# A change to a kernel

A Trainium2 kernel in Tile. Each change is traced through the code before it is run; then its result is given, and at the end why.

## The inputs

From the reference program:

~~~python
D_MODEL = 1024
BATCH = 1
SEQ = 512
DEPTH = 2
DA_HEADS = 4
DA_QK_DIM = 64
DA_V_DIM = 2 * DA_QK_DIM
DA_ROT_DIM = DA_QK_DIM // 4
ROPE_THETA = 500000.0
Q_BLOCK = 128
RET_HEADS = 4
RET_QK_DIM = 32
RET_V_DIM = 2 * RET_QK_DIM
RET_THETA = 10000.0
RET_CHUNK = 128
POOL_GROUPS = 4
POOL_DIM = 64
POOL_WINDOWS = (2, 4, 8, 16)
DA_WIDTH = DA_HEADS * DA_V_DIM
RET_WIDTH = RET_HEADS * RET_V_DIM
POOL_WIDTH = POOL_GROUPS * POOL_DIM
MIX_WIDTH = DA_WIDTH + RET_WIDTH + POOL_WIDTH
SPLIT_SIZES = (DA_HEADS * 2 * DA_QK_DIM, DA_HEADS * 2 * DA_QK_DIM, DA_WIDTH,
               RET_HEADS * RET_QK_DIM, RET_HEADS * RET_QK_DIM, RET_WIDTH, RET_WIDTH,
               POOL_WIDTH)
IN_WIDTH = 2560
D_FF = 2816
CONV_WIDTH = 3
EPS = 1e-6
kernel_name = "hymba_style_diffattn_retention_pool_hybrid"
_drawn_inputs = setup_inputs
def setup_inputs(seed: int = 0) -> dict:
    key = jax.random.key(seed)
    ks = jax.random.split(key, 24)
    f32 = jnp.float32
    def nrm(k, shape, scale):
        return jax.random.normal(k, shape, f32) * scale
    def gain(k, shape):
        return 1.0 + 0.05 * jax.random.normal(k, shape, f32)
    L = DEPTH
    return {
        "x": nrm(ks[0], (BATCH, SEQ, D_MODEL), 1.0),
        "norm_mix_pre": gain(ks[1], (L, D_MODEL)),
        "norm_mix_post": gain(ks[2], (L, D_MODEL)),
        "w_in": nrm(ks[3], (L, D_MODEL, IN_WIDTH), D_MODEL ** -0.5),
        "lambda_q1": nrm(ks[4], (L, DA_QK_DIM), 0.1),
        "lambda_k1": nrm(ks[5], (L, DA_QK_DIM), 0.1),
        "lambda_q2": nrm(ks[6], (L, DA_QK_DIM), 0.1),
        "lambda_k2": nrm(ks[7], (L, DA_QK_DIM), 0.1),
        "diff_subln": gain(ks[8], (L, DA_V_DIM)),
        "ret_norm": gain(ks[9], (L, RET_WIDTH)),
        "pool_w": nrm(ks[10], (L, POOL_GROUPS, POOL_DIM, POOL_DIM), POOL_DIM ** -0.5),
        "pool_scale": 0.5 + 0.1 * jax.random.normal(ks[11], (L, POOL_WIDTH), f32),
        "w_out": nrm(ks[12], (L, MIX_WIDTH, D_MODEL), MIX_WIDTH ** -0.5),
        "norm_mlp_pre": gain(ks[13], (L, D_MODEL)),
        "norm_mlp_post": gain(ks[14], (L, D_MODEL)),
        "w_up": nrm(ks[15], (L, D_MODEL, 2 * D_FF), D_MODEL ** -0.5),
        "conv_w": nrm(ks[16], (L, CONV_WIDTH, 2 * D_FF), CONV_WIDTH ** -0.5),
        "conv_b": nrm(ks[17], (L, 2 * D_FF), 0.02),
        "w_down": nrm(ks[18], (L, D_FF, D_MODEL), D_FF ** -0.5),
    }
def setup_inputs(seed=0):
    import zlib
    import numpy as np
    out = dict(_drawn_inputs(seed))
    spreads = {}
    factors = {}
    for name, (base, spread) in spreads.items():
        noise = np.random.default_rng([zlib.crc32(name.encode()), seed]).standard_normal(out[name].shape)
        drawn = base * np.exp(spread * noise) if base else spread * noise
        out[name] = __import__('jax').numpy.asarray(drawn.astype(out[name].dtype))
    for name, factor in factors.items():
        out[name] = (out[name] * factor).astype(out[name].dtype)
    return out
~~~

## The kernel

This version passes the check below. Parts that the changes do not touch are left out, as marked.

~~~python
# ... lines 1 to 6 stand in the diff
from concourse import mybir
from concourse._compat import with_exitstack
F32 = mybir.dt.float32
F32R = mybir.dt.float32r
I32 = mybir.dt.int32
AF = mybir.ActivationFunctionType
# ... lines 13 to 18 stand in the diff
DEPTH = 2
NT = S // P
KC = D // P
# ... lines 22 to 28 left out
NW = 6
NRAW = 3
_CONST_PARTS = [
    ("ident", 128), ("mask", 128), ("decay", 512), ("xi", 128), ("zeta", 4), ("bm", 4),
# ... lines 33 to 40 left out
_PAR_PARTS = [("conv", 44 * 4), ("gmix", 8), ("gmlp", 8), ("subln", 1), ("retn", 2), ("pools", 2), ("pw", 256)]
_PAR_AT = {}
# ... lines 43 to 47 left out
def _constants():
# ... lines 49 to 65 left out
    pos = np.arange(S, dtype=np.float32)
    for name, rot, theta in (("a", 16, 500000.0), ("r", 32, 10000.0)):
# ... lines 68 to 70 left out
        for f, fn in (("cos", np.cos), ("sin", np.sin)):
            t = fn(ang).reshape(NT, P, half).transpose(1, 0, 2)
# ... lines 73 to 80 left out
def tile_trunk(ctx: ExitStack, tc: tile.TileContext, x, win, wout, wup, wdown, gpost, par, lam, const, out):
    nc = tc.nc
    te, ve, se, ge, sy = nc.tensor, nc.vector, nc.scalar, nc.gpsimd, nc.sync
    one = ctx.enter_context(tc.tile_pool(name="one", bufs=1))
    wp = ctx.enter_context(tc.tile_pool(name="wp", bufs=NW))
    rp = ctx.enter_context(tc.tile_pool(name="rp", bufs=NRAW))
    t4p = ctx.enter_context(tc.tile_pool(name="t4p", bufs=2))
# ... lines 88 to 94 stand in the diff
        return f"{s}_{uid[0]}"
    TAGS = {"m": ["m"] * 4, "x": ["s", "s", "b", "o"]}
    BUFS = {"m": 4, "s": 2, "b": 1, "o": 1}
    def bank(tag, shape=(P, 512)):
        return pp.tile(list(shape), F32, tag=tag, name=nm("ps_" + tag), bufs=BUFS[tag])
    ROLES = {"any": list(range(8)), "p0": [0, 1, 2], "p1": [3, 4], "aT": [5, 6], "on": [7]}
    turn = {r: 0 for r in ROLES}
    def t2(role="any", w=512):
        ring = ROLES[role]
        k = ring[turn[role] % len(ring)]
        turn[role] += 1
        return t2p.tile([P, w], F32, tag=f"t2_{k}", name=nm("t2"), padded_shape=[P, 512])
    def t4():
        return t4p.tile([P, D], F32, tag="t4", name=nm("t4"))
    def small(w):
        return sp.tile([P, w], F32, tag="sm", name=nm("sm"), padded_shape=[P, 16])
    def rot_tmp(w):
        return sp.tile([P, w], F32, tag="rt", name=nm("rt"), bufs=2, padded_shape=[P, 256])
    cst = one.tile([P, NCONST], F32, tag="cst", name="cst")
    def C(name):
        lo, hi = _CONST_AT[name]
        return cst[:, lo:hi]
    ident = C("ident")
    xs = one.tile([P, NT, D], F32, tag="xs", name="xs")
    hth = one.tile([P, KC, S], F32R, tag="hth", name="hth")
    htl = one.tile([P, KC, S], F32R, tag="htl", name="htl")
    units = []
    for l in range(DEPTH):
        for s in range(5):
            for j in range(4):
                units.append((win[l, s, j], ("in", l, j)))
        for k in range(KC):
            units.append((wout[l, k], ("out", l, k)))
# ... lines 128 to 134 left out
    state = {"dma": 0, "split": 0, "free": NW, "space": None}
    params = {}
    def load_params(l):
        t = one.tile([P, NPAR], F32, tag="par", name=nm("par"))
        se.dma_start(t, par[l])
        pr = {k: t[:, lo:hi] for k, (lo, hi) in _PAR_AT.items()}
# ... lines 141 to 149 left out
        ve.tensor_tensor(out=lp.rearrange("p (a d) -> p a d", a=2), in0=lv[:, :, 0, :], in1=lv[:, :, 1, :], op=ALU.mult)
# ... lines 151 to 155 left out
        ve.tensor_tensor(out=nl, in0=le[:, 1:2], in1=le[:, 0:1], op=ALU.subtract)
# ... lines 157 to 159 left out
    def emit_dma():
# ... lines 161 to 164 left out
        r = rp.tile([P, D], F32, tag="raw", name=nm("raw"))
        sy.dma_start(r, units[j][0])
        raws[j] = r
    def emit_split():
        j = state["split"]
# ... lines 170 to 172 left out
        if kind == "out" and i >= KC - 3:
            if state["space"] is None:
                return False
            n = 2 * (i - KC + 3)
            h, lo = state["space"][:, n, :], state["space"][:, n + 1, :]
        else:
            if state["free"] == 0:
                return False
            state["free"] -= 1
            h = wp.tile([P, D], F32R, tag="wh", name=nm("wh"))
            lo = wp.tile([P, D], F32R, tag="wl", name=nm("wl"))
        state["split"] += 1
        r = raws.pop(j)
        if kind == "down":
            se.copy(h, r)
            ve.tensor_tensor(out=lo, in0=r, in1=h.bitcast(F32), op=ALU.subtract)
        else:
            pr = params[l]
            if kind == "out":
                cuts = [(0, D, pr["ws"][:, i:i + 1])]
            else:
                g = pr["gmix" if kind == "in" else "gmlp"]
                cuts = [(c * 512, c * 512 + 512, g[:, 2 * i + c:2 * i + c + 1]) for c in range(2)]
            for a, b, sc in cuts:
                se.activation(h[:, a:b], r[:, a:b], AF.Copy, scale=sc)
# ... lines 198 to 249 stand in the diff
        del halves[j]
        kind, l, i = units[j][1]
        if kind != "out" or i < KC - 3:
            pending.append(2)
    def tick():
        for i in range(len(pending)):
            pending[i] -= 1
        while pending and pending[0] <= 0:
# ... lines 258 to 272 stand in the diff
        ve.tensor_scalar(v, ss, inv_n, EPS, op0=ALU.mult, op1=ALU.add)
        ve.tensor_scalar(hv, ss, 0.5 * inv_n, 0.5 * EPS, op0=ALU.mult, op1=ALU.add)
        ve.tensor_scalar(y.bitcast(I32), v.bitcast(I32), -0.5, RSQRT_MAGIC, op0=ALU.mult, op1=ALU.add)
        for _ in range(3):
            if n == 1:
                ve.tensor_scalar(t, y, y, hv, op0=ALU.mult, op1=ALU.mult)
                ve.tensor_scalar(y, t, 1.5, y, op0=ALU.subtract, op1=ALU.mult)
            else:
                ve.tensor_tensor(out=t, in0=y, in1=y, op=ALU.mult)
                ve.tensor_tensor(out=t, in0=t, in1=hv, op=ALU.mult)
                ve.scalar_tensor_tensor(y, t, 1.5, y, op0=ALU.subtract, op1=ALU.mult)
        return y
    def norm_token(t):
        ss = small(1)
        h = t4()
        se.activation(h, xs[:, t, :], AF.Square, accum_out=ss)
        r = rsqrt(ss, 1, 1.0 / D)
        se.activation(h, xs[:, t, :], AF.Copy, scale=r)
        return h
    def transpose_token(t, h, tags):
        for half in range(2):
            b = bank(tags[half])
            for c in range(4):
                kc = half * 4 + c
                te.transpose(b[:, c * P:(c + 1) * P], h[:, kc * P:(kc + 1) * P], ident)
            bv = b.rearrange("p (c q) -> p c q", c=4)
            dh = hth[:, half * 4:half * 4 + 4, t * P:(t + 1) * P]
            se.copy(dh, bv)
            ve.tensor_tensor(out=htl[:, half * 4:half * 4 + 4, t * P:(t + 1) * P], in0=bv, in1=dh.bitcast(F32), op=ALU.subtract)
    def finish_token(t, ys, gp):
        ss = small(2)
        yg = [t2(), t2()]
        for h in range(2):
            scr = t2()
            se.activation(scr, ys[h], AF.Square, accum_out=ss[:, h:h + 1])
        for h in range(2):
            ve.tensor_tensor(out=yg[h], in0=ys[h], in1=gp[:, h * 512:(h + 1) * 512], op=ALU.mult)
        s1 = small(1)
        ve.tensor_tensor(out=s1, in0=ss[:, 0:1], in1=ss[:, 1:2], op=ALU.add)
        r = rsqrt(s1, 1, 1.0 / D)
        for h in range(2):
            xh = xs[:, t, h * 512:(h + 1) * 512]
            ve.scalar_tensor_tensor(xh, yg[h], r, xh, op0=ALU.mult, op1=ALU.add)
    def load_gain(row):
        g = one.tile([P, D], F32, tag="gain", name=nm("gain"))
# ... lines 318 to 326 stand in the diff
            kc = 2 * j + c
            sl = slice(t * P, (t + 1) * P)
            mm3(ps, hth[:, kc, sl], htl[:, kc, sl], wh[:, c * 512:(c + 1) * 512], wl[:, c * 512:(c + 1) * 512],
                start=(kc == 0), stop=(kc == KC - 1))
    def item_feat(ps, j, ft, u, a=0, b=S):
        wh, wl = halves[u]
        for c in range(2):
            kc = 2 * j + c
            sl = slice(c * 512 + ft * P, c * 512 + (ft + 1) * P)
            mm3(ps[:, a:b], wh[:, sl], wl[:, sl], hth[:, kc, a:b], htl[:, kc, a:b], start=(kc == 0), stop=(kc == KC - 1))
    CHUNKS = {0: (1, range(0, 4)), 1: (2, range(4, 6)), 2: (3, range(6, 7)), 3: (4, range(7, 8))}
    def chunk_tiles(which):
        res = {}
        for w in which:
            tg, ks = CHUNKS[w]
            th = one.tile([P, len(ks), S], F32R, tag=f"ch{tg}", name=nm("ch"))
            tl = one.tile([P, len(ks), S], F32R, tag=f"cl{tg}", name=nm("cl"))
            for c, k in enumerate(ks):
                res[k] = (th, tl, c)
# ... lines 346 to 363 stand in the diff
    emit_dma()
    se.dma_start(cst[:, P:], const[:, P:])
    load_params(0)
    emit_dma()
# ... lines 368 to 383 stand in the diff
    q_order = (0, 1, 2, 3)
    for l in range(DEPTH):
        pr = params[l]
        u0 = unit[0]
        U = one.tile([P, 12 * 512], F32, tag="U", name=nm("U"))
        qT = U[:, 0:2048].rearrange("p (h s) -> p h s", h=4)
        kT = U[:, 2048:4096].rearrange("p (h s) -> p h s", h=4)
        vv = U[:, 4096:6144].rearrange("p (t f) -> p t f", t=4)
        vr = one.tile([P, NT, 256], F32, tag="U4", name=nm("vr"))
        sg = one.tile([P, 2, S], F32, tag="gain", name=nm("sg"))
        rtok = [one.tile([P, 2, 256], F32, tag=f"ch{3 + f}", name=nm("rtok")) for f in range(2)]
        pooled = [one.tile([P, S], F32, tag=f"cl{3 + f}", name=nm("pooled")) for f in range(2)]
        mixc = chunk_tiles([0, 1])
        def rope(src, groups, width, half, cos, sin):
            v = src.rearrange("p (g d) -> p g d", d=width)
            rot = v[:, :, 0:2 * half].rearrange("p g (s e) -> p g s e", s=2)
            n = groups * 2 * half
            shp = [P, groups, 2, half]
            ct, st = rot_tmp(n), rot_tmp(n)
            cv = ct.rearrange("p (g s e) -> p g s e", g=groups, s=2)
            sv = st.rearrange("p (g s e) -> p g s e", g=groups, s=2)
            cb = cos.unsqueeze(1).unsqueeze(1).to_broadcast(shp)
            sb = sin.unsqueeze(1).unsqueeze(1).to_broadcast(shp)
            ve.tensor_tensor(out=cv, in0=rot, in1=cb, op=ALU.mult)
            ve.tensor_tensor(out=sv, in0=rot, in1=sb, op=ALU.mult)
            ve.tensor_tensor(out=v[:, :, 0:half], in0=cv[:, :, 0, :], in1=sv[:, :, 1, :], op=ALU.subtract)
            ve.tensor_tensor(out=v[:, :, half:2 * half], in0=cv[:, :, 1, :], in1=sv[:, :, 0, :], op=ALU.add)
        cosa = C("cosa").rearrange("p (t e) -> p t e", t=NT)
# ... lines 412 to 459 stand in the diff
                          rhs=kT[64 * m:64 * m + 64, h, 0:n], start=True, stop=True)
                ve.tensor_tensor(out=sb[:, n - P:n], in0=sb[:, n - P:n], in1=C("mask"), op=ALU.add)
                ve.tensor_reduce(nm2[:, m:m + 1], sb[:, 0:n], axis=AX.X, op=ALU.max, negate=True)
# ... lines 463 to 470 stand in the diff
            ve.tensor_tensor(out=c2, in0=rc[:, 1:2], in1=pr["nlam"], op=ALU.mult)
# ... lines 472 to 478 stand in the diff
            b = bank("b")
            for k in range(i + 1):
                te.transpose(b[:, k * P:(k + 1) * P], a[:, k * P:(k + 1) * P], ident)
# ... lines 482 to 489 stand in the diff
                o_of[i] = bank("o")
            o = o_of[i]
# ... lines 492 to 498 stand in the diff
                ss = small(4)
                ve.tensor_reduce(ss, sq.rearrange("p (h d) -> p h d", h=4), axis=AX.X, op=ALU.add)
                r = rsqrt(ss, 4, 1.0 / P)
                on = t2("on")
# ... lines 503 to 511 stand in the diff
            dh = th[:, 0:n, i * P:(i + 1) * P]
            se.copy(dh, bv)
            ve.tensor_tensor(out=tl[:, 0:n, i * P:(i + 1) * P], in0=bv, in1=dh.bitcast(F32), op=ALU.subtract)
        def unit_e(i):
# ... lines 516 to 527 stand in the diff
        def ret_1(c):
            tok = rtok[c // 2][:, c % 2, :]
            b = bank("b")
            te.transpose(b[:, 0:P], tok[:, 0:P], ident)
            te.transpose(b[:, P:2 * P], tok[:, P:2 * P], ident)
            w = t4()
            qe, kq, kz = w[:, 0:512], w[:, 512:768], w[:, 768:896]
            ge.memset(qe, 0.0)
            zeta = C("zeta").unsqueeze(2).to_broadcast([P, 4, 32])
            ve.tensor_tensor(out=kz.rearrange("p (h d) -> p h d", h=4), in0=tok[:, 128:256].rearrange("p (h d) -> p h d", h=4), in1=zeta, op=ALU.mult)
            for h in range(4):
                sl = slice(32 * h, 32 * h + 32)
                se.copy(qe[sl, h * P:(h + 1) * P], b[sl, 0:P])
# ... lines 541 to 558 stand in the diff
            if c > 0:
                te.matmul(b[:, 0:256], lhsT=kq[:, P:2 * P], rhs=st_bd[0], start=True, stop=False, skip_group_check=True)
# ... lines 561 to 578 stand in the diff
            ve.tensor_reduce(mu, ob, axis=AX.X, op=ALU.add)
            ve.tensor_scalar(mu, mu, 1.0 / 64, None, op0=ALU.mult)
# ... lines 581 to 588 stand in the diff
            ve.tensor_reduce(ss, sq.rearrange("p (h d) -> p h d", h=4), axis=AX.X, op=ALU.add)
# ... lines 590 to 612 stand in the diff
            def window(dst, src, lag, sl=slice(0, P)):
                ve.tensor_copy(dst[sl, 0:lag], src[sl, 0:lag])
                ve.tensor_tensor(out=dst[sl, lag:S], in0=src[sl, lag:S], in1=src[sl, 0:S - lag], op=ALU.add)
            window(a, u, 1)
            if f == 1:
                window(b2, a, 2)
                window(a, b2, 4)
            window(b2, a, 8 if f else 2, slice(64, 128))
            fx = C("fix").rearrange("p (f e) -> p f e", f=2)
# ... lines 622 to 669 stand in the diff
                banks[s, t] = bank("m")
            u = u0 + 4 * s + j
            (item_feat if s == 4 else item_tok)(banks[s, t], j, t, u)
            if rel:
# ... lines 674 to 688 stand in the diff
                if t not in ys:
# ... lines 690 to 699 stand in the diff
                if hook is not None:
# ... lines 701 to 735 stand in the diff
        conv = pr["conv"].rearrange("p (f c) -> p f c", c=4)
        U2 = one.tile([P, 12, S], F32, tag="U", name=nm("U2"))
        U3 = one.tile([P, 2, S], F32, tag="U4", name=nm("U3"))
        def act32(k):
            return U2[:, k - KC, :] if k < KC + 12 else U3[:, k - KC - 12, :]
        slots = chunk_tiles(range(4))
        gates = {}
        def conv_f(ps, f):
            acc = t2()
            se.activation(acc, ps, AF.Identity, bias=conv[:, f, 3:4], scale=conv[:, f, 2:3])
            ve.scalar_tensor_tensor(acc[:, 1:S], ps[:, 0:S - 1], conv[:, f, 1:2], acc[:, 1:S], op0=ALU.mult, op1=ALU.add)
            ve.scalar_tensor_tensor(acc[:, 2:S], ps[:, 0:S - 2], conv[:, f, 0:1], acc[:, 2:S], op0=ALU.mult, op1=ALU.add)
            return acc
        def up_done(ps, g, ft):
            if ft < 2:
# ... lines 751 to 757 stand in the diff
                gt = gates.pop(k)
                if k < KC:
                    ve.tensor_tensor(out=acc, in0=acc, in1=gt, op=ALU.mult)
                    ah, al, c = slots[k]
                    se.copy(ah[:, c, :], acc)
# ... lines 763 to 769 stand in the diff
            bks = {}
            def up_item(j, ft, a, b, rel, done_):
                if ft not in bks:
                    bks[ft] = bank(tags[ft])
                item_feat(bks[ft], j, ft, u0 + 4 * g + j, a, b)
                if rel:
                    release(u0 + 4 * g + j)
                if done_:
                    up_done(bks[ft], g, ft)
# ... lines 779 to 786 stand in the diff
        split_at = set()
        def prep_act(k):
            if k in slots or k >= NFF:
                return
            dst = (hth, htl, k - KC) if k < 2 * KC else slots[k - 2 * KC]
# ... lines 792 to 798 stand in the diff
                split_at.add(k)
                prep_act(KC + 2 * (k - 2))
                prep_act(KC + 2 * (k - 2) + 1)
# ... lines 802 to 804 left out
        q_order = (2, 3, 0, 1)
        plan = [(k, t) for pair in ((0, 1), (2, 3)) for k in range(2) for t in pair]
# ... lines 807 to 813 stand in the diff
    import concourse.bacc as _bacc
    import concourse.tile as _tile
    from concourse import mybir as _mybir
    from concourse.bass_utils import run_bass_kernel_spmd as _run
    a = {k: _np.asarray(v) for k, v in inputs.items()}
    L = DEPTH
# ... lines 820 to 822 left out
    pw = _np.zeros((L, P, 256), _np.float32)
    for g in range(4):
        r, f = g % 2, g // 2
        pw[:, 64 * r:64 * r + 64, 128 * f + 64 * r:128 * f + 64 * r + 64] = a["pool_w"][:, g]
    lam = _np.concatenate([a["lambda_q1"], a["lambda_k1"], a["lambda_q2"], a["lambda_k2"]], axis=-1)
    par = _np.concatenate([
        conv, cols(a["norm_mix_pre"]), cols(a["norm_mlp_pre"]), a["diff_subln"][:, :, None],
        cols(a["ret_norm"]), cols(a["pool_scale"]), pw], axis=-1)
    win = a["w_in"].reshape(L, 4, 2, P, 5, 512).transpose(0, 4, 1, 3, 2, 5).reshape(L, 5, 4, P, D)
    wup = a["w_up"].reshape(L, 4, 2, P, 2, NG, 256).transpose(0, 5, 1, 3, 2, 4, 6).reshape(L, NG, 4, P, D)
    gpost = _np.stack([a["norm_mix_post"], a["norm_mlp_post"]], axis=1).reshape(2 * L, D)
    feed = {
        "x": a["x"].reshape(S, D), "win": win, "wout": a["w_out"].reshape(L, KC, P, D), "wup": wup,
        "wdown": a["w_down"].reshape(L, NFF, P, D), "gpost": gpost, "par": par, "lam": lam, "cst": _constants(),
# ... lines 837 to 839 left out
    for name, v in feed.items():
        v = _np.ascontiguousarray(v)
        arrays[f"in_{name}"] = v
        args.append(nc.dram_tensor(f"in_{name}", v.shape, _mybir.dt.from_np(v.dtype), kind="ExternalInput").ap())
    args.append(nc.dram_tensor("out_0", (S, D), _mybir.dt.float32, kind="ExternalOutput").ap())
# ... lines 845 to 848 left out
~~~

## The check

Each version is built for the chip and then run in the instruction-level simulator with its race detector on. The run must end, and the outputs must be finite and agree with the reference within bounds. A version can fail by a data race, a semaphore race, a deadlock, NaN or inf, wrong values, a read of memory that it has not written, or a refusal by the build. The simulator fills memory that was never written with NaN and refuses most reads of bytes that still belong to an earlier tile. Tile gives a tile its slot at its first write; tiles of one tag take their slots in the order in which the code first writes them, while other ready work may be reordered; a deadlock over slots is found when the kernel is built. The race detector takes semaphore waits and drains, with what follows from them, as order. Queue order serves between TensorE's matmuls and transposes, except in the row-tile case below; on another engine it does not order a compute instruction's write after an earlier compute instruction's read, whatever the distance. It also counts as data races, when nothing orders them, two engines on one PSUM bank and 32-partition quadrant, reads included; two matmuls from different row tiles of one tiling mode into one bank and quadrant; and two Pool instructions in which different Q7 cores both read or both write the same 16 partitions, the cores being counted from each operand's start partition. A wait on an engine's compute instruction covers its earlier compute instructions. Most reads of SBUF or PSUM bytes last written under another tensor's name are refused, padding included.

## Change 1, to the kernel above

~~~diff
--- before.py
+++ after.py
@@ -1,6 +1,6 @@
 import math
 from collections import deque
-from contextlib import ExitStack
+from contextlib import ExitStack, contextmanager
 import numpy as np
 import concourse.bass as bass
 import concourse.tile as tile
@@ -13,6 +13,7 @@
 ALU = mybir.AluOpType
 AX = mybir.AxisListType
 PSUM = bass.MemoryType.PSUM
+ORDER = mybir.DependencyInfo(mybir.DependencyClass.NoSync, mybir.DependencyReason.SCHED_ONLY)
 P = 128
 D = 1024
 S = 512
@@ -88,7 +89,6 @@
     t2p = ctx.enter_context(tc.tile_pool(name="t2p", bufs=1))
     sp = ctx.enter_context(tc.tile_pool(name="sp", bufs=12))
     pp = ctx.enter_context(tc.tile_pool(name="pp", bufs=1, space=PSUM))
-    pass
     uid = [0]
     def nm(s):
         uid[0] += 1
@@ -198,52 +198,7 @@
                 ve.scalar_tensor_tensor(lo[:, a:b], r[:, a:b], sc, h[:, a:b].bitcast(F32), op0=ALU.mult, op1=ALU.subtract)
         halves[j] = (h, lo)
         emit_dma()
-        chain(clk["p"], A(D), V(D))
         return True
-    clk = {"p": 0.0, "v": 0.0, "s": 0.0}
-    done = {}
-    tasks = []
-    bank_free = {"s": [0.0, 0.0], "b": [0.0], "o": [0.0]}
-    def on_pe(cost, *needs):
-        clk["p"] = max([clk["p"]] + [done[k] for k in needs]) + cost
-        return clk["p"]
-    def chain(t, *ops):
-        for e, c in ops:
-            t = clk[e] = max(clk[e], t + 0.1) + c
-        return t
-    def V(n, small=0):
-        return ("v", 0.2 + n / 960.0 + 0.2 * small)
-    def A(n):
-        return ("s", 0.25 + n / 1400.0)
-    class Task:
-        def __init__(self, key, fn, needs=(), banks=()):
-            self.key, self.fn, self.needs, self.banks = key, fn, list(needs), banks
-        def ready(self):
-            if not all(k in done for k in self.needs):
-                return False
-            t = max([done[k] for k in self.needs] + [sorted(bank_free[b])[n - 1] for b, n in self.banks] + [0.0])
-            return t <= clk["p"]
-        def emit(self):
-            tasks.remove(self)
-            for k in self.needs:
-                force(k)
-            for b, n in self.banks:
-                clk["p"] = max(clk["p"], sorted(bank_free[b])[n - 1])
-            on_pe(0.0, *self.needs)
-            self.fn()
-            assert self.key in done, self.key
-    def frees(b, t):
-        r = bank_free[b]
-        r[r.index(min(r))] = t
-    def force(key):
-        if key not in done:
-            next(t for t in tasks if t.key == key).emit()
-    def side():
-        while True:
-            t = next((t for t in tasks if t.ready()), None)
-            if t is None:
-                return
-            t.emit()
     pending = deque()
     def release(j):
         assert j in halves
@@ -258,15 +213,28 @@
             pending.popleft()
             state["free"] += 1
         emit_split()
-    def main(cost, fn, u, needs=()):
-        side()
-        for k in needs:
-            force(k)
+    STEP = 200
+    clock = [10 * STEP]
+    @contextmanager
+    def at(p):
+        old = tc.cur_priority
+        tc.cur_priority = int(p)
+        yield
+        tc.cur_priority = old
+    line = []
+    def mm(*a, **k):
+        r = te.matmul(*a, **k)
+        if line:
+            tc.add_manual_dep(r.ins, line[-1].ins.name, ORDER, reason="order of main groups")
+        line.append(r)
+        return r
+    def main(fn, u):
         while u not in halves:
             assert emit_split()
-        on_pe(cost, *needs)
-        fn()
-        tick()
+        with at(clock[0]):
+            fn()
+            tick()
+        clock[0] += STEP
     def rsqrt(ss, n, inv_n):
         w = small(4 * n)
         v, hv, y, t = (w[:, i * n:(i + 1) * n] for i in range(4))
@@ -318,9 +286,9 @@
         se.dma_start(g, gpost[row:row + 1, :].to_broadcast([P, D]))
         return g
     def mm3(ps, lh, ll, rh, rl, start, stop):
-        te.matmul(ps, lhsT=lh, rhs=rh, start=start, stop=False)
-        te.matmul(ps, lhsT=lh, rhs=rl, start=False, stop=False)
-        te.matmul(ps, lhsT=ll, rhs=rh, start=False, stop=stop)
+        mm(ps, lhsT=lh, rhs=rh, start=start, stop=False)
+        mm(ps, lhsT=lh, rhs=rl, start=False, stop=False)
+        mm(ps, lhsT=ll, rhs=rh, start=False, stop=stop)
     def item_tok(ps, j, t, u):
         wh, wl = halves[u]
         for c in range(2):
@@ -346,18 +314,6 @@
         return res
     def load_x(t):
         se.dma_start(xs[:, t, :], x[t * P:(t + 1) * P, :])
-    h_tiles = {}
-    def start_token(t):
-        h_tiles[t] = norm_token(t)
-        done["h", t] = 0.0
-    def transpose_task(key, t, tags):
-        def fn():
-            transpose_token(t, h_tiles.pop(t), tags)
-            done[key] = chain(on_pe(0.9), A(512), V(512), V(512))
-            for tg in tags:
-                if tg in bank_free:
-                    frees(tg, done[key])
-        tasks.insert(0, Task(key, fn, [("h", t)], [(b, tags.count(b)) for b in sorted(set(tags)) if b in bank_free]))
     se.dma_start(cst[:, 0:P], const[:, 0:P])
     load_x(0)
     load_x(1)
@@ -368,16 +324,12 @@
     emit_dma()
     load_x(2)
     load_x(3)
-    start_token(0)
-    start_token(1)
     for t in range(2):
-        transpose_task(("hT", 0, t), t, (("s", "s"), ("b", "o"))[t])
-        force(("hT", 0, t))
+        transpose_token(t, norm_token(t), (("s", "s"), ("b", "o"))[t])
     emit_split()
     emit_split()
     for t in (2, 3):
-        start_token(t)
-        transpose_task(("hT", 0, t), t, (("s", "s"), ("b", "o"))[t - 2])
+        transpose_token(t, norm_token(t), (("s", "s"), ("b", "o"))[t - 2])
     for _ in range(NW - 2):
         emit_split()
     unit = [0]
@@ -412,48 +364,35 @@
         sina = C("sina").rearrange("p (t e) -> p t e", t=NT)
         cosr = C("cosr").rearrange("p (t e) -> p t e", t=NT)
         sinr = C("sinr").rearrange("p (t e) -> p t e", t=NT)
-        toks = deque()
-        def qk_done(ps, t, dst, scale, key):
-            while len(toks) >= 2:
-                force(toks.popleft())
+        def qk_done(ps, t, dst, scale):
             tok = t4()[:, 0:512]
             se.copy(tok, ps)
             rope(tok, 8, 64, 8, cosa[:, t, :], sina[:, t, :])
-            done["rope", key] = chain(clk["p"], A(512), V(128), V(128), V(64), V(64))
-            def tr():
+            with at(task_p - STEP):
                 b = bank("b")
                 for h in range(4):
                     te.transpose(b[:, h * P:(h + 1) * P], tok[:, h * P:(h + 1) * P], ident)
                 se.activation(dst[:, :, t * P:(t + 1) * P], b.rearrange("p (h q) -> p h q", h=4), AF.Copy, scale=scale)
-                done[key] = chain(on_pe(0.44), A(512))
-                frees("b", done[key])
-            tasks.insert(0, Task(key, tr, [("rope", key)], [("b", 1)]))
-            toks.append(key)
         def v_done(ps, t):
             se.copy(vv[:, t, :], ps)
-            done["v", l, t] = chain(clk["p"], A(512))
         def r_done(ps, t):
             tok = rtok[t // 2][:, t % 2, :]
             se.copy(tok, ps[:, 0:256])
             se.copy(vr[:, t, :], ps[:, 256:512])
             rope(tok, 8, 32, 16, cosr[:, t, :], sinr[:, t, :])
-            done["r", l, t] = chain(clk["p"], A(256), A(256), V(256), V(256), V(128), V(128))
         def gu_done(ps, ft):
             if ft < 2:
-                th = t2("p1")
-                se.activation(th, ps, AF.Tanh, scale=0.5)
-                ve.scalar_tensor_tensor(sg[:, ft, :], th, 1.0, ps, op0=ALU.add, op1=ALU.mult)
-                done["gu", l, ft] = chain(clk["p"], A(512), V(512))
+                se.activation(sg[:, ft, :], ps, AF.Tanh, scale=0.5)
+                ve.scalar_tensor_tensor(sg[:, ft, :], sg[:, ft, :], 1.0, ps, op0=ALU.add, op1=ALU.mult)
             else:
                 se.copy(pooled[ft - 2], ps)
-                done["gu", l, ft] = chain(clk["p"], A(512))
         pa, aT_of, o_of = {}, {}, {}
+        busy = []
         def unit_a(h, i):
             n = (i + 1) * P
             nm2 = small(2)
             sm2 = small(2)
             ptiles = []
-            t0 = t1 = 0.0
             for m in range(2):
                 sb = bank("s")
                 te.matmul(sb[:, 0:n], lhsT=qT[64 * m:64 * m + 64, h, i * P:(i + 1) * P],
@@ -463,8 +402,6 @@
                 p = t2(f"p{m}")
                 se.activation(p[:, 0:n], sb[:, 0:n], AF.Exp, bias=nm2[:, m:m + 1], accum_out=sm2[:, m:m + 1])
                 ptiles.append(p)
-                t1 = chain(on_pe(n / 597.0), V(128), V(n), A(n + 140))
-                frees("s", t1)
             rc = small(2)
             ve.reciprocal(rc, sm2)
             c2 = small(1)
@@ -472,7 +409,6 @@
             se.activation(ptiles[1][:, 0:n], ptiles[1][:, 0:n], AF.Copy, scale=c2)
             ve.scalar_tensor_tensor(ptiles[0][:, 0:n], ptiles[0][:, 0:n], rc[:, 0:1], ptiles[1][:, 0:n], op0=ALU.mult, op1=ALU.add)
             pa[h, i] = ptiles[0]
-            done["A", l, h, i] = chain(t1, V(0), V(0), A(n), V(n))
         def unit_b(h, i):
             n = (i + 1) * P
             a = pa.pop((h, i))
@@ -482,8 +418,6 @@
             aT = t2("aT")
             se.copy(aT[:, 0:n], b[:, 0:n])
             aT_of[h, i] = aT
-            done["B", l, h, i] = chain(on_pe(0.11 * (i + 1)), A(n))
-            frees("b", done["B", l, h, i])
         def unit_c(h, i):
             aT = aT_of.pop((h, i))
             if h == 0:
@@ -492,7 +426,6 @@
             for k in range(i + 1):
                 te.matmul(o[:, h * P:(h + 1) * P], lhsT=aT[:, k * P:(k + 1) * P], rhs=vv[:, k, h * P:(h + 1) * P],
                           start=(k == 0), stop=(k == i))
-            t = on_pe(0.22 * (i + 1))
             if h == 3:
                 sq = t2("p1")
                 se.activation(sq, o, AF.Square)
@@ -503,9 +436,6 @@
                 ve.tensor_tensor(out=on.rearrange("p (h d) -> p h d", h=4), in0=o.rearrange("p (h d) -> p h d", h=4),
                                  in1=r.unsqueeze(2).to_broadcast([P, 4, P]), op=ALU.mult)
                 o_of[i] = on
-                t = chain(t, A(512), V(512), V(0, 12), V(512))
-                frees("o", t)
-            done["C", l, h, i] = t
         def to_mix(b, kc0, n, i):
             bv = b[:, 0:n * P].rearrange("p (c q) -> p c q", c=n)
             th, tl, _ = mixc[kc0]
@@ -516,12 +446,9 @@
             on = o_of.pop(i)
             b = bank("b")
             for h in range(4):
-                te.transpose(b[:, h * P:(h + 1) * P], on[:, h * P:(h + 1) * P], ident)
+                r = te.transpose(b[:, h * P:(h + 1) * P], on[:, h * P:(h + 1) * P], ident)
+            busy.append(r)
             to_mix(b, 0, 4, i)
-            done["E", l, i] = chain(on_pe(0.44), A(512), V(512))
-            frees("b", done["E", l, i])
-            if i == NT - 1:
-                state["space"] = one.tile([P, 6, D], F32R, tag="U", name=nm("U_w"))
         ret = {}
         st_bd = [None]
         on_of = {}
@@ -541,18 +468,11 @@
             ve.tensor_copy(kq[:, 0:P], b[:, P:2 * P])
             ve.tensor_tensor(out=kq[:, P:2 * P], in0=b[:, 0:P], in1=C("xi"), op=ALU.mult)
             ret[c] = (qe, kq, kz)
-            t = on_pe(0.22)
-            tv = chain(t, V(128), V(128), V(128))
-            t = max(tv, chain(t, A(0), A(0), A(0), A(0)))
-            done["R1", l, c] = t
-            frees("b", t)
         def ret_2(c):
             qe, kq, kz = ret[c]
             b = bank("b")
             te.matmul(b, lhsT=kq[:, 0:P], rhs=qe, start=True, stop=True)
             ve.tensor_tensor(out=qe, in0=b, in1=C("decay"), op=ALU.mult)
-            done["R2", l, c] = chain(on_pe(0.86), V(512))
-            frees("b", done["R2", l, c])
         def ret_3(c):
             ind, kq, kz = ret.pop(c)
             b = bank("b")
@@ -561,18 +481,14 @@
             for h in range(4):
                 te.matmul(b[:, 64 * h:64 * h + 64], lhsT=ind[:, h * P:(h + 1) * P], rhs=vr[:, c, 64 * h:64 * h + 64],
                           start=(c == 0), stop=True, skip_group_check=True)
-            t = on_pe(1.7 + (0.43 if c else 0.0))
             if c < NT - 1:
                 bu = bank("s")
                 te.matmul(bu[:, 0:256], lhsT=kz, rhs=vr[:, c, :], start=True, stop=True)
                 ns = one.tile([P, 256], F32, tag="state", name=nm("state"), bufs=2)
                 bm = C("bm").unsqueeze(2).to_broadcast([P, 4, 64])
                 ve.tensor_tensor(out=ns.rearrange("p (h d) -> p h d", h=4), in0=bu[:, 0:256].rearrange("p (h d) -> p h d", h=4), in1=bm, op=ALU.mult)
-                t = chain(on_pe(0.43), V(256))
-                frees("s", t)
                 if c > 0:
                     ve.scalar_tensor_tensor(ns, st_bd[0], C("cd"), ns, op0=ALU.mult, op1=ALU.add)
-                    t = chain(t, V(256))
                 st_bd[0] = ns
             ob = b[:, 0:256].rearrange("p (h d) -> p h d", h=4)
             mu = small(4)
@@ -581,8 +497,6 @@
             oc = kq
             ov = oc.rearrange("p (h d) -> p h d", h=4)
             ve.tensor_tensor(out=ov, in0=ob, in1=mu.unsqueeze(2).to_broadcast([P, 4, 64]), op=ALU.subtract)
-            t = chain(t, V(256), V(0), V(256))
-            frees("b", t)
             sq = t2("p1", 256)
             se.activation(sq, oc, AF.Square)
             ss = small(4)
@@ -590,23 +504,20 @@
             r = rsqrt(ss, 4, 1.0 / 64)
             ve.tensor_tensor(out=ov, in0=ov, in1=r.unsqueeze(2).to_broadcast([P, 4, 64]), op=ALU.mult)
             on_of[c] = oc
-            done["R3", l, c] = chain(t, A(256), V(256), V(0, 12), V(256))
         def ret_4(c):
             oc = on_of.pop(c)
             b = bank("b")
             for f in range(2):
-                te.transpose(b[:, f * P:(f + 1) * P], oc[:, f * P:(f + 1) * P], ident)
+                r = te.transpose(b[:, f * P:(f + 1) * P], oc[:, f * P:(f + 1) * P], ident)
+            busy.append(r)
             tmp = t2("p1", 256)
             tv = tmp.rearrange("p (f q) -> p f q", f=2)
             sl = slice(c * P, (c + 1) * P)
             ve.tensor_tensor(out=tv, in0=b[:, 0:256].rearrange("p (f q) -> p f q", f=2), in1=sg[:, :, sl], op=ALU.mult)
-            t = chain(on_pe(0.22), V(256))
-            frees("b", t)
             th, tl, _ = mixc[4]
             dh = th[:, :, sl]
             se.copy(dh, tv)
             ve.tensor_tensor(out=tl[:, :, sl], in0=tv, in1=dh.bitcast(F32), op=ALU.subtract)
-            done["R4", l, c] = chain(t, A(256), V(256))
         def pool_f(f):
             u = pooled[f]
             a, b2 = t2("p0"), t2("p0")
@@ -622,48 +533,36 @@
             for sl, w in ((slice(0, 64), a), (slice(64, 128), b2)):
                 ve.tensor_tensor(out=w[sl, 0:16], in0=w[sl, 0:16], in1=fx[sl, f, :], op=ALU.mult)
                 ve.scalar_tensor_tensor(u[sl, :], w[sl, :], C("winv")[sl, f:f + 1], u[sl, :], op0=ALU.mult, op1=ALU.subtract)
-            done["P", l, f] = chain(clk["p"], *([V(512)] * (6 if f else 4)))
         def pool_mm(f):
             b = bank("b")
-            te.matmul(b, lhsT=pr["pw"][:, f * P:(f + 1) * P], rhs=pooled[f], start=True, stop=True)
+            r = te.matmul(b, lhsT=pr["pw"][:, f * P:(f + 1) * P], rhs=pooled[f], start=True, stop=True)
+            busy.append(r)
             mixc.update(chunk_tiles([2 + f]))
             dh, dl, _ = mixc[6 + f]
             se.copy(dh[:, 0, :], b)
             ve.tensor_tensor(out=dl[:, 0, :], in0=b, in1=dh[:, 0, :].bitcast(F32), op=ALU.subtract)
-            done["PM", l, f] = chain(on_pe(0.86), A(512), V(512))
-            frees("b", done["PM", l, f])
-        order = [(h, i) for i in range(NT) for h in range(4)]
-        for n, (h, i) in enumerate(order):
-            if n >= 2:
-                tasks.append(Task(("C", l, *order[n - 2]), lambda a=order[n - 2]: unit_c(*a),
-                                  [("B", l, *order[n - 2])] + [("v", l, t) for t in range(order[n - 2][1] + 1)]
-                                  + ([("C", l, *order[n - 3])] if n >= 3 else [])
-                                  + ([("E", l, order[n - 2][1] - 1)] if order[n - 2][0] == 3 and order[n - 2][1] else []),
-                                  [("o", 1)] if order[n - 2][0] == 0 else []))
-            if n >= 1:
-                tasks.append(Task(("B", l, *order[n - 1]), lambda a=order[n - 1]: unit_b(*a),
-                                  [("A", l, *order[n - 1])] + ([("C", l, *order[n - 3])] if n >= 3 else []), [("b", 1)]))
-            if h == 2 and i > 0:
-                tasks.append(Task(("E", l, i - 1), lambda i=i - 1: unit_e(i), [("C", l, 3, i - 1)], [("b", 1)]))
-            tasks.append(Task(("A", l, h, i), lambda a=(h, i): unit_a(*a),
-                              [(w, l, t) for w in ("tq", "tk") for t in range(i + 1)]
-                              + ([("B", l, *order[n - 3])] if n >= 3 else []) + ([("A", l, *order[n - 1])] if n else []), [("s", 2)]))
-        last = order[-2:]
-        tasks.append(Task(("C", l, *last[0]), lambda: unit_c(*last[0]), [("B", l, *last[0]), ("C", l, 1, 3)]))
-        tasks.append(Task(("B", l, *last[1]), lambda: unit_b(*last[1]), [("A", l, *last[1]), ("C", l, 1, 3)], [("b", 1)]))
-        tasks.append(Task(("C", l, *last[1]), lambda: unit_c(*last[1]), [("B", l, *last[1]), ("C", l, *last[0]), ("E", l, 2)]))
-        tasks.append(Task(("E", l, 3), lambda: unit_e(3), [("C", l, 3, 3)], [("b", 1)]))
-        for c in range(NT):
-            tasks.append(Task(("R4", l, c), lambda c=c: ret_4(c), [("R3", l, c), ("gu", l, 0), ("gu", l, 1)], [("b", 1)]))
-            tasks.append(Task(("R3", l, c), lambda c=c: ret_3(c), [("R2", l, c)] + ([("R3", l, c - 1)] if c else []), [("b", 1), ("s", 1)]))
-            tasks.append(Task(("R2", l, c), lambda c=c: ret_2(c), [("R1", l, c)], [("b", 1)]))
-            tasks.append(Task(("R1", l, c), lambda c=c: ret_1(c), [("r", l, c)] + [("tk", l, t) for t in range(NT)]
-                              + ([("R4", l, c - 2)] if c >= 2 else []), [("b", 1)]))
-        for f in range(2):
-            tasks.append(Task(("PM", l, f), lambda f=f: pool_mm(f), [("P", l, f)] + [("R1", l, c) for c in range(NT)], [("b", 1)]))
-            tasks.append(Task(("P", l, f), lambda f=f: pool_f(f), [("gu", l, 2 + f), ("B", l, 3, 3)]))
-        dones = [lambda ps, t: qk_done(ps, t, qT, 0.125, ("tq", l, t)), lambda ps, t: qk_done(ps, t, kT, 1.0, ("tk", l, t)),
-                 v_done, r_done, gu_done]
+        def attention():
+            for i in range(NT):
+                for h in range(4):
+                    unit_a(h, i)
+                    unit_b(h, i)
+                    unit_c(h, i)
+                unit_e(i)
+        def retention(c):
+            ret_1(c)
+            ret_2(c)
+            ret_3(c)
+        def gated():
+            for c in range(NT):
+                ret_4(c)
+                if c + 2 < NT:
+                    retention(c + 2)
+        def pooling():
+            for f in range(2):
+                pool_f(f)
+            for f in range(2):
+                pool_mm(f)
+        dones = [lambda ps, t: qk_done(ps, t, qT, 0.125), lambda ps, t: qk_done(ps, t, kT, 1.0), v_done, r_done, gu_done]
         banks = {}
         def in_item(s, j, t, rel):
             if (s, t) not in banks:
@@ -674,15 +573,26 @@
                 release(u)
             if j == 3:
                 dones[s](banks.pop((s, t)), t)
+        task_p = clock[0] + 16 * STEP
         for s in range(5):
             od = q_order if s == 0 else range(NT)
             for pair in (od[0:2], od[2:4]):
                 for j in range(4):
                     for t in pair:
-                        need = [("hT", 2 * l, t)] if s == 0 else [("hT", 2 * l, x) for x in range(NT)] if s == 4 else []
-                        main(1.3, lambda: in_item(s, j, t, t == od[3]), u0 + 4 * s + j, need)
+                        main(lambda: in_item(s, j, t, t == od[3]), u0 + 4 * s + j)
+                if s == 4:
+                    with at(task_p + (8 + 2 * pair[0]) * STEP):
+                        (pooling if pair[0] else gated)()
+            if s == 2:
+                with at(task_p):
+                    attention()
+                state["space"] = one.tile([P, 6, D], F32R, tag="U", name=nm("U_w"))
+            if s == 3:
+                with at(task_p + 6 * STEP):
+                    retention(0)
+                    retention(1)
         unit[0] += 20
-        def project(kn, lhs, plan, tags, u0, stage, gain, needs, last=False, hook=None):
+        def project(kn, lhs, plan, tags, u0, gain, last=False, hook=None, after={}):
             ys = {}
             gp = None
             def item(k, t, rel):
@@ -690,10 +600,15 @@
                     ys[t] = [bank(tg) for tg in tags[t]]
                 lh, ll = lhs(k, t)
                 wh, wl = halves[u0 + k]
+                r = None
                 for a, w, first in ((lh, wh, True), (lh, wl, False), (ll, wh, False)):
                     for h in range(2):
-                        te.matmul(ys[t][h], lhsT=a, rhs=w[:, h * 512:(h + 1) * 512],
+                        m = mm(ys[t][h], lhsT=a, rhs=w[:, h * 512:(h + 1) * 512],
                                   start=(k == 0 and first), stop=(k == kn - 1 and w is wh and a is ll))
+                        r = r or m
+                if k == 0:
+                    for x in after.get(t, ()):
+                        tc.add_manual_dep(r.ins, x.ins.name, ORDER, reason="banks")
                 if rel:
                     release(u0 + k)
             for n, (k, t) in enumerate(plan):
@@ -701,35 +616,22 @@
                     hook(k)
                 if k == kn - 1 and gp is None:
                     gp = gain()
-                main(1.3, lambda: item(k, t, all(kk != k for kk, _ in plan[n + 1:])), u0 + k, needs(k, t))
+                main(lambda: item(k, t, all(kk != k for kk, _ in plan[n + 1:])), u0 + k)
                 if k < kn - 1:
                     continue
-                finish_token(t, ys[t], gp)
-                tt = chain(clk["p"], A(600), A(600), V(0), V(0, 9), V(512), V(512))
-                for tg in tags[t]:
-                    if tg in bank_free:
-                        frees(tg, tt)
-                if last:
-                    sy.dma_start(out[t * P:(t + 1) * P, :], xs[:, t, :])
-                else:
-                    if len(h_tiles) >= 2:
-                        force(("hT", stage, next(iter(h_tiles))))
-                    h_tiles[t] = norm_token(t)
-                    done["h", t] = chain(tt, A(D + 140), V(0, 9), A(D))
-                    transpose_task(("hT", stage, t), t, tags[t])
+                with at(clock[0] - STEP):
+                    finish_token(t, ys[t], gp)
+                    if last:
+                        sy.dma_start(out[t * P:(t + 1) * P, :], xs[:, t, :])
+                    else:
+                        transpose_token(t, norm_token(t), tags[t])
         def mix_lhs(k, t):
             a, b, c = mixc[k]
             return a[:, c, t * P:(t + 1) * P], b[:, c, t * P:(t + 1) * P]
-        def mix_needs(k, t):
-            return [("E", l, t)] if k < 4 else [("R4", l, t)] if k < 6 else [("PM", l, k - 6)]
-        def mix_gain():
-            for c in range(NT):
-                force(("R4", l, c))
-            return load_gain(2 * l)
         plan = [(k, t) for k in range(KC) for t in (0, 1)] + [(k, t) for k in range(4) for t in (2, 3)]
         plan += [(k, t) for t in (2, 3) for k in range(4, KC)]
         project(KC, mix_lhs, plan, {0: ("m", "m"), 1: ("m", "m"), 2: ("s", "s"), 3: ("b", "o")},
-                unit[0], 2 * l + 1, mix_gain, lambda k, t: mix_needs(k, t) + [("E", l, NT - 1)] * (k >= KC - 3) + [("R4", l, c) for c in range(NT) if t > 1])
+                unit[0], lambda: load_gain(2 * l), after={2: busy, 3: busy})
         state["space"] = None
         unit[0] += KC
         gain2 = load_gain(2 * l + 1)
@@ -751,7 +653,6 @@
                 acc = conv_f(ps, 2 * g + ft)
                 se.activation(acc, acc, AF.Gelu_apprx_tanh)
                 gates[2 * g + ft] = acc
-                chain(clk["p"], A(512), V(512), V(512), A(512))
             else:
                 k = 2 * g + ft - 2
                 acc = conv_f(ps, NFF + k)
@@ -763,7 +664,6 @@
                     ve.tensor_tensor(out=al[:, c, :], in0=acc, in1=ah[:, c, :].bitcast(F32), op=ALU.subtract)
                 else:
                     ve.tensor_tensor(out=act32(k), in0=acc, in1=gt, op=ALU.mult)
-                chain(clk["p"], A(512), V(512), V(512), V(512))
         u0 = unit[0]
         for g in range(NG):
             tags = ["m"] * 4 if g % 2 == 0 else ["s", "s", "b", "o"]
@@ -779,8 +679,7 @@
             for a, b in ((0, 256), (256, 512)) if g == 0 else ((0, S),):
                 for j in range(4):
                     for ft in range(4):
-                        need = [("hT", 2 * l + 1, t) for t in range(a // P, b // P)] if g == 0 else []
-                        main((b - a) / 394.0, lambda: up_item(j, ft, a, b, b == S and ft == 3, b == S and j == 3), u0 + 4 * g + j, need)
+                        main(lambda: up_item(j, ft, a, b, b == S and ft == 3, b == S and j == 3), u0 + 4 * g + j)
         unit[0] += 4 * NG
         if l + 1 < DEPTH:
             load_params(l + 1)
@@ -792,7 +691,6 @@
             src = act32(k)
             se.copy(dst[0][:, dst[2], :], src)
             ve.tensor_tensor(out=dst[1][:, dst[2], :], in0=src, in1=dst[0][:, dst[2], :].bitcast(F32), op=ALU.subtract)
-            chain(clk["p"], A(512), V(512))
             slots[k] = dst
         def hook(k):
             if k >= 2 and k not in split_at:
@@ -807,7 +705,7 @@
         plan += [(k, t) for k in range(2, NFF - 4) for t in range(NT)]
         plan += [(k, t) for t in q_order for k in range(NFF - 4, NFF)]
         project(NFF, act_lhs, plan, {0: ("s", "s"), 1: ("b", "o"), 2: ("m", "m"), 3: ("m", "m")},
-                unit[0], 2 * l + 2, lambda: gain2, lambda k, t: [], l == DEPTH - 1, hook)
+                unit[0], lambda: gain2, l == DEPTH - 1, hook)
         unit[0] += NFF
 def kernel(**inputs):
     import numpy as _np
~~~

### Trace

1. Hunks in order.
- `contextmanager` import; `ORDER` constant; a `pass` removed.
- The emulated clocks (`clk`, `done`, `tasks`, `chain`, `force`, `side`) go. `at(p)` sets `tc.cur_priority`, `mm` chains main matmuls with NoSync edges, and `main(fn, u)` is shorter.
- `mm3` uses `mm`; token start and transpose become direct calls (tags `t4`, `s`, `b`, `o`).
- `qk_done` emits its transposes at once, at `task_p - STEP`. `gu_done` puts its tanh in `sg` instead of a `p1` tile.
- The units lose their bookkeeping. `busy` collects the last transposes and pool matmuls. `attention`, `retention`, `gated` and `pooling` call the units directly, after s=2, s=3, and the two pairs of s=4.
- The `U_w` tile is made right after `attention()`.
- `project` loses `stage` and `needs` and gains `after`. MLP code loses `chain` and `needs`.

2. Names. Does any printed line still use a removed one? `chain(`, `done[`, `force(`, `frees(` and `h_tiles` are all deleted where the diff shows them. The first `project` call passes five positionals, the gain lambda and `after=`. The second passes the gain lambda, `l == DEPTH - 1` and `hook`, matching `(kn, lhs, plan, tags, u0, gain, last, hook, after)`. `task_p` is assigned before the s loop, so the closure in `qk_done` finds it. Lambdas passed to `main` run at once, so late binding does no harm. The left-out lines cannot be checked.

3. Method for slots. Tiles of one tag are first written in code order. If at each first write in code order the tag has a slot whose user has no later access, code order itself is a valid schedule, and priorities cannot close a cycle. Each tag needs that count. The added edges must also point back to earlier code.

4. Edges. `tc.add_manual_dep(r.ins, line[-1].ins.name, ORDER, ...)` goes from the new matmul to the previous one. `tc.add_manual_dep(r.ins, x.ins.name, ...)` goes from the first matmul of t=2 or 3 to members of `busy`, all traced earlier in that layer. In both the later instruction is "from", the same direction as the edges that queue traced instructions behind an earlier one. Every edge points back in code order, all on TensorE, where issue order is enough for an ordering hint.

5. `t4`, two slots. `qk_done`: one tile, finished by the transposes in the same call. `retention(0)` and `retention(1)` hold two, since `oc = kq` lives in `w` until `ret_4`. `gated`: `ret_4(0)` ends the first, `retention(2)` takes it; `ret_4(1)`, `retention(3)`; `ret_4(2)`, `ret_4(3)`. Peak is two. Between s=3 and `gated`, main calls `gu_done` only, which takes no `t4`. The next `norm_token` stands in `project`, with none live.

6. PSUM. `m` has four: main pairs hold two each, ended by `dones`. Mix: t=0,1 hold four; `finish_token(0, ...)` ends two before `transpose_token(0, ..., ("m","m"))` asks. `b` has one: `qk_done`, `unit_b`, `unit_e`, `ret_1`, `ret_2`, `ret_3`, `ret_4`, `pool_mm` each read it out before the next `bank("b")`. `ret_3` keeps `b` open while it takes `s`, not another `b`. `o`: made at h=0, last read at h=3, before the next i. `s`: `unit_a` takes two, both read within the unit. Then t=2 in mix takes `s`,`s` and t=3 `b`,`o`, all idle in code order.

7. `t2`. First trip i=0,h=0: `p0` slot 0, `p1` slot 3, `aT` slot 5. h=1: slots 1, 4, 6. h=2: 2, 3, 5, whose earlier users ended in the direct A, B, C calls. At h=3 `sq` takes the next `p1` and `on` takes 7, read by `unit_e(i)` directly after. `pool_f(0)` ends before `pool_f(1)` reuses the ring. No tile outlives its turn.

8. Single-slot tags. `gain`: `sg` is last read in `ret_4(3)`, ahead of `load_gain(2 * l)` at k=7; those rows end in `finish_token` before `gain2`. `ch3`/`cl3`: `pool_mm(0)` writes over `rtok[0]` and `pooled[0]`; the former ended with `ret_1(1)`, the latter with the pool matmul. `ch4`/`cl4`: `rtok[1]` ended with `ret_1(3)` inside `gated`, which precedes `pooling`. `state`, two slots: for c=2 the old state and the new one are live, and state 0 ended at c=1.

9. `U`. Can `state["space"]`, set earlier than before, let a split overwrite q, k or v? It is set after `attention()` is traced, the last reader of `qT`, `kT` and `vv`. Its tile needs slot `U`, so its first write waits for those readers. Splits of out units 5 to 7 merely wait; attention needs no later weight. Units 0 to 4 take five of six `wp` slots as before. `U2` comes after `project` has ended with `U_w`.

10. Values read in the right order. `attention` follows s=0, 1, 2, so every q, k, v write is traced first. `retention(0)` follows all `r_done`. `gated` follows ft 0 and 1, so `sg` is complete; `pooling` follows ft 2 and 3. `mixc[6]`, `mixc[7]` are made before `project`. In `gu_done`, the vector operation reads and writes the same elements of `sg` in place with `ps` its only PSUM input. The Trainium skill's PSUM page permits one PSUM tensor input per VectorE instruction, so it is legal.

11. Accumulation under reordering. The same PSUM page warns that a second `first_mm` in a bank clears an open group's bits. In `unit_c`, heads share bank `o`. For i=1, k=0 may be ready before `vv[:, 1]` while head 1 is ready too: could head 1 start between? Both are TensorE writes of one tile and bank, which keep queue order in the tracing; nothing in the new code lifts that. The order of the issue heap itself cannot be seen, so a small doubt stays. Main groups, including the two halves of g=0 sharing banks, are fixed by `line`. `ret_3` accumulates over overlapping columns, so its order follows data.

12. Row tiles. `unit_a` uses K=64 from partitions 0 and 64, each into its own `s` tile; reuse of a slot follows the Exp read, so matmuls of different row tiles are separated by a wait.

13. hth. Down transposes write `hth` from the first finished token at k=21; activations held there are k=8 to 15, all traced before the per-token tail k=18 to 21. Tile holds the write back behind those reads.

14. Weighing. Slots balance for every printed tag, edges point backwards, and no read moved ahead of its writer. The riskiest new access is the split into `U_w`, closed by creating it after `attention()` in the same tag `U`. Remaining risks, in order: the group order in bank `o`, and the builder accepting `SCHED_ONLY` and `cur_priority`. A pass is forecast.

Verdict before the run: it passes the check (chance of passing: 75 in 100).

### Result

The version passed the check.

## Why change 1 passed

A near version deadlocked:

~~~text
DeadlockException: Deadlock detected!
Tile par_724_4126 (needed by I-4127, InstDMACopy from kernel.py::139) is waiting for a slot of tag 'par' of pool 'one' (bufs=1); all of that tag's slots are held by par_2_86.
Tile t4_367_1600 (needed by I-1601, InstMemset from kernel.py::462) is waiting for a slot of tag 't4' of pool 't4p' (bufs=2); all of that tag's slots are held by t4_347_1506, t4_357_1552.
Tile gain_428_1990 (needed by I-1991, InstDMACopy from kernel.py::286) is waiting for a slot of tag 'gain' of pool 'one' (bufs=1); all of that tag's slots are held by sg_51_271.
[cut]
~~~

From that version to this one:

~~~diff
--- before.py
+++ after.py
@@ -549,12 +549,13 @@
                     unit_c(h, i)
                 unit_e(i)
-        def retention():
-            for c in range(NT):
-                ret_1(c)
-                ret_2(c)
-                ret_3(c)
+        def retention(c):
+            ret_1(c)
+            ret_2(c)
+            ret_3(c)
         def gated():
             for c in range(NT):
                 ret_4(c)
+                if c + 2 < NT:
+                    retention(c + 2)
         def pooling():
             for f in range(2):
@@ -589,5 +590,6 @@
             if s == 3:
                 with at(task_p + 6 * STEP):
-                    retention()
+                    retention(0)
+                    retention(1)
         unit[0] += 20
         def project(kn, lhs, plan, tags, u0, gain, last=False, hook=None, after={}):
~~~

The easiest place to break is tag `t4`, with `bufs=2`. `ret_1` takes `w = t4()`, and `oc = kq` with `on_of[c] = oc` keeps that tile in use until the transposes of `ret_4(c)` read it. So each chunk holds a slot from `ret_1(c)` to `ret_4(c)`.

The near version's `retention()` traced all four chunks after s=3, before `gated()`. Chunk 2 then needs a third slot. The `ret_4(0)` that would end a tile comes later in the code. Its transposes, the last readers of `oc`, do not read `sg`, but they write a tile of tag `b`, which has one slot, and by code order that first write comes after those of chunks 2 and 3. The `b` tile of `ret_1(2)` cannot be released, since its readers write into the `t4` tile that has no slot. The message fits: `t4_367_1600`, needed by `I-1601`, an InstMemset (`ge.memset(qe, 0.0)`), waits on `t4_347_1506` and `t4_357_1552`, likely chunks 0 and 1. The waits on `gain`, held by `sg_51_271`, and on `par` likely follow from it: `ret_4` cannot finish with `sg`.

Here `retention(0)` and `retention(1)` take both slots, and `gated` calls `ret_4(c)` before `retention(c + 2)`, so at most two are held. The rule, that first writes of one tag keep code order, is the one stated with the check. The old kernel had the task need `("R4", l, c - 2)` for `R1`. The near version's deadlock is found in the build, so it gives no program.

The trace in hindsight. The forecast was right. Step 5 decided it: it counted `t4` through `ret_4(0)`, `retention(2)`, `ret_4(1)`, `retention(3)` and found a peak of two, the very count that the near version exceeds with three. Step 14 ranked the split into `U_w` as riskiest, while the near run broke on `t4`; step 5 had already closed that.

Step 11 rested on queue order and left a doubt about the issue heap, and step 2 left unprinted lines open. The pass settles that the builder accepts `SCHED_ONLY` and `tc.cur_priority`, and that the group order in bank `o` held for this build in the simulator. It shows nothing about the chip, where this version was not run.

To carry over. When an explicit task scheduler is replaced by direct calls in code order, follow each tile to its last read, through views such as `oc = kq`, and count how many of its tag are live at each first write against `bufs`.
